# A change to a kernel

A Trainium2 kernel in Tile for eight cores. Each change is traced through the code before it is run; then its result is given, and at the end why.

## The inputs

From the reference program:

~~~python
D_MODEL = 1024
BATCH = 1
SEQ = 256
DEPTH = 1
GRID_W = 64
CTX_LEN = 256
HEAD_DIM = 64
A_HEADS = 8
A_KV_HEADS = 2
A_GROUP = A_HEADS // A_KV_HEADS
WINDOW = 128
BLOCK = 128
A_SCALE = HEAD_DIM ** -0.5
MLA_HEADS = 8
MLA_NOPE = 64
MLA_ROPE = 32
MLA_V = 64
MLA_Q_LORA = 384
MLA_KV_LORA = 256
MLA_SCALE = (MLA_NOPE + MLA_ROPE) ** -0.5
A_Q_W = A_HEADS * HEAD_DIM
A_KV_W = A_KV_HEADS * HEAD_DIM
PROJ_SPLITS = (A_Q_W, A_Q_W + A_KV_W, A_Q_W + 2 * A_KV_W, A_Q_W + 2 * A_KV_W + MLA_Q_LORA,
               A_Q_W + 2 * A_KV_W + MLA_Q_LORA + MLA_KV_LORA)
PROJ_WIDTH = A_Q_W + 2 * A_KV_W + MLA_Q_LORA + MLA_KV_LORA + MLA_ROPE
MIX_WIDTH = A_HEADS * HEAD_DIM + MLA_HEADS * MLA_V
N_EXPERTS = 32
TOP_K = 4
D_FF = 1024
SWIGLU_LIMIT = 7.0
SWIGLU_ALPHA = 1.702
MOE_BLOCK = 256
ROPE_BASE = 10000.0
EPS = 1e-6
NEG_INF = -1e30
kernel_name = 'hybrid_swa_mla_moe_dit_layer'
_drawn_inputs = setup_float32
def setup_float32(seed: int = 0) -> dict:
    key = jax.random.key(0)
    ks = jax.random.split(key, 24)
    f32 = jnp.float32
    L, D = DEPTH, D_MODEL
    def nrm(k, shape, scale):
        return jax.random.normal(k, shape, f32) * scale
    return {
        'x': nrm(ks[0], (BATCH, SEQ, D), 1.0),
        'c': nrm(ks[1], (BATCH, D), 1.0),
        'ctx': nrm(ks[2], (BATCH, CTX_LEN, D), 1.0),
        'c_ctx': nrm(ks[3], (D,), 1.0),
        'w_ada': nrm(ks[4], (L, D, 6 * D), 0.5 * D ** -0.5),
        'b_ada': nrm(ks[5], (L, 6 * D), 0.02),
        'g_mix_pre': 1.0 + nrm(ks[6], (L, D), 0.1),
        'g_mix_post': 1.0 + nrm(ks[7], (L, D), 0.1),
        'w_in': nrm(ks[8], (L, D, PROJ_WIDTH), D ** -0.5),
        'sink': nrm(ks[9], (L, A_HEADS), 1.0),
        'g_q_a': 1.0 + nrm(ks[10], (L, MLA_Q_LORA), 0.1),
        'w_uq': nrm(ks[11], (L, MLA_Q_LORA, MLA_HEADS * (MLA_NOPE + MLA_ROPE)), MLA_Q_LORA ** -0.5),
        'g_kv_a': 1.0 + nrm(ks[12], (L, MLA_KV_LORA), 0.1),
        'w_ukv': nrm(ks[13], (L, MLA_KV_LORA, MLA_HEADS * (MLA_NOPE + MLA_V)), MLA_KV_LORA ** -0.5),
        'w_o': nrm(ks[14], (L, MIX_WIDTH, D), MIX_WIDTH ** -0.5),
        'g_ffn_pre': 1.0 + nrm(ks[15], (L, D), 0.1),
        'g_ffn_post': 1.0 + nrm(ks[16], (L, D), 0.1),
        'w_router': nrm(ks[17], (L, D, N_EXPERTS), D ** -0.5),
        'b_router': nrm(ks[18], (L, N_EXPERTS), 0.01),
        'w_gate_up': nrm(ks[19], (L, N_EXPERTS, D, 2 * D_FF), D ** -0.5),
        'b_gate_up': nrm(ks[20], (L, N_EXPERTS, 2 * D_FF), 0.02),
        'w_down': nrm(ks[21], (L, N_EXPERTS, D_FF, D), D_FF ** -0.5),
        'b_down': nrm(ks[22], (L, N_EXPERTS, D), 0.02),
    }
def setup_float32(seed=0):
    import zlib
    import numpy as np
    out = dict(_drawn_inputs(seed))
    spreads = {}
    factors = {'sink': 8.0, 'b_gate_up': 8.0, 'b_down': 8.0, 'g_q_a': 3.477, 'b_router': 4.927}
    for name, (base, spread) in spreads.items():
        noise = np.random.default_rng([zlib.crc32(name.encode()), seed]).standard_normal(out[name].shape)
        drawn = base * np.exp(spread * noise) if base else spread * noise
        out[name] = jnp.asarray(drawn.astype(out[name].dtype))
    for name, factor in factors.items():
        out[name] = (out[name] * factor).astype(out[name].dtype)
    return out
def setup_inputs():
    return {k: jnp.asarray(v).astype(jnp.bfloat16) for k, v in setup_float32(0).items()}
~~~

## The kernel

This version passes the check below. Parts that the changes do not touch are left out, as marked.

~~~python
import numpy as np
import ml_dtypes
import concourse.bass as bass
from concourse import mybir
ACTF = mybir.ActivationFunctionType
ALU = mybir.AluOpType
AX = mybir.AxisListType
BF = mybir.dt.bfloat16
F32 = mybir.dt.float32
EPS = 1e-6
A_SCALE = 64 ** -0.5
B_SCALE = 96 ** -0.5
GROUPS = [list(range(8))]
CAP = 64
RING = 16
def input_shard_spec():
    r8 = ("core_a", "core_b", "hbm")
    return {
        "x": (None, r8, None),
        "ctx": (None, r8, None),
        "w_ada": (None, None, r8),
        "b_ada": (None, r8),
        "sink": (None, r8),
        "w_uq": (None, None, r8),
        "w_ukv": (None, None, r8),
        "w_gate_up": (None, r8, None, None),
        "b_gate_up": (None, r8, None),
        "w_down": (None, r8, None, None),
        "b_down": (None, r8, None),
    }
def _rope_tables():
    def ang(rot):
        row = np.repeat(np.arange(4, dtype=np.float32), 64)
# ... lines 34 to 44 left out
def _consts():
# ... lines 46 to 49 left out
    m0 = np.where(i[None, :] <= i[:, None], 0.0, -1e30)
    m1 = np.where(i[None, :] >= i[:, None], 0.0, -1e30)
    return np.concatenate([pa, pb, m0, m1, up], axis=1).astype(ml_dtypes.bfloat16)
def _blocks():
    blk = np.zeros((8, 512))
    for r in range(8):
        blk[r, r * 64:(r + 1) * 64] = 1.0
    return blk.astype(ml_dtypes.bfloat16)
def kernel(tc, ins, outs):
    nc = tc.nc
    out = outs[0]
    PE, DVE, ACT, POOL, SP = nc.tensor, nc.vector, nc.scalar, nc.gpsimd, nc.sync
    def sync_dep(later, earlier, why):
        tc.add_manual_dep(later.ins, earlier.ins.name,
                          mybir.DependencyInfo(mybir.DependencyClass.Sync, mybir.DependencyReason.DATA), reason=why)
    def mm(o, l, r, start, stop):
        return PE.matmul(o, l, r, start=start, stop=stop, skip_group_check=True)
    tabs_d = nc.inline_tensor(_rope_tables(), name="rope_tabs")
    cst_d = nc.inline_tensor(_consts(), name="const_mats")
# ... lines 69 to 76 stand in the diff
        return pp.tile([128, 512], F32, name=name, tag="b")
    def bank16(name):
        return pp.tile([128, 1024], BF, name=name, tag="b")
    p1_cm = tc.sbuf_pool(name="ph1", bufs=1)
    p1 = p1_cm.__enter__()
    epst = pool.tile([128, 1], F32, name="epst")
    DVE.memset(epst[:], EPS)
    warm = pool.tile([128, 1], F32, name="warm")
    ACT.activation(warm[:], epst[:], ACTF.Sqrt)
    xt = pool.tile([64, 1024], BF, name="xt")
    wada = p1.tile([128, 8, 768], BF, name="wada")
    wada_src = ins["w_ada"][0].rearrange("(k p) f -> p k f", p=128)
    crow = p1.tile([16, 128], BF, name="crow")
    SP.dma_start(out=xt[0:32, :], in_=ins["x"][0])
    ACT.dma_start(out=xt[32:64, :], in_=ins["ctx"][0])
    SP.dma_start(out=crow[0:8, :], in_=ins["c"][0].rearrange("(k p) -> k p", p=128))
    ACT.dma_start(out=crow[8:16, :], in_=ins["c_ctx"][:].rearrange("(k p) -> k p", p=128))
    for g in range(4):
        SP.dma_start(out=wada[:, 2 * g:2 * g + 2, :], in_=wada_src[:, 2 * g:2 * g + 2, :])
    bada = p1.tile([1, 768], BF, name="bada")
    SP.dma_start(out=bada[:], in_=ins["b_ada"][:, :])
    grow = p1.tile([40, 128], BF, name="grow")
    ofs = 0
    gofs = {}
    for nme, n in (("g_mix_pre", 8), ("g_mix_post", 8), ("g_ffn_pre", 8), ("g_ffn_post", 8), ("g_q_a", 3), ("g_kv_a", 2)):
        gofs[nme] = ofs
        SP.dma_start(out=grow[ofs:ofs + n, :], in_=ins[nme][0].rearrange("(k p) -> k p", p=128))
        ofs += n
    NR = ofs
    pid_sp = SP.partition_id()
    pid_pe = PE.partition_id()
    pid_dve = DVE.partition_id()
    onest = pool.tile([128, 128], BF, name="ones")
    POOL.memset(onest[:], 1.0)
    ones = onest[:]
    idx = pool.tile([128, 128], F32, name="idx")
    POOL.iota(idx[:], [[1, 128]], base=0, channel_multiplier=-1, allow_small_or_imprecise_dtypes=True)
    identt = pool.tile([128, 128], BF, name="ident")
    DVE.tensor_scalar(identt[:], idx[:], 0.0, None, ALU.is_equal)
    ident = identt[:]
    identf = pool.tile([32, 32], F32, name="identf")
# ... lines 118 to 139 stand in the diff
    DVE.scalar_tensor_tensor(junk[:, 512:1024], xt[:, 512:1024], 1.0, xt[:, 512:1024], ALU.mult, ALU.mult, accum_out=ss[:, 1:2])
    s1 = pool.tile([64, 1], F32, name="s1")
    DVE.tensor_tensor(s1[:], ss[:, 0:1], ss[:, 1:2], ALU.add)
    rx = pool.tile([64, 1], F32, name="rx")
# ... lines 144 to 149 stand in the diff
    xmsg = p1.tile([128, 512], BF, name="xmsg")
    DVE.tensor_copy(xmsg[:], xp0[:, 0:512])
    xall = p1.tile([128, 8, 512], BF, name="xall")
    trc = bank16("trc")
    PE.transpose(trc[:, 0:16], crow[:], ident[0:16, 0:16])
# ... lines 155 to 157 left out
    ACT.activation(th[:], ccol[:], ACTF.Tanh, scale=0.5)
    sc = pool.tile([128, 16], BF, name="sc")
    DVE.tensor_scalar(th[:], th[:], 0.5, 0.5, ALU.mult, ALU.add)
# ... lines 161 to 171 stand in the diff
    with tc.collective(replica_groups=GROUPS, shared_outs=[xall[:], mall[:]], sems=2) as cc:
        inc = cc.remote_dma_broadcast_einops(xall[:], xmsg[:], remote_sem=cc.sems[0], repeat="R p f -> S p R f")
# ... lines 174 to 217 stand in the diff
    for k in range(8):
# ... lines 219 to 252 stand in the diff
            src = ins["w_gate_up"][0, e].rearrange("(k p) (g c f) -> c p k g f", p=128, g=2, c=4)[j]
            for g in range(2):
                paced(dst[:, :, g, :], src[:, :, g, :], after)
        else:
            dst = w[:].rearrange("p (k f) -> p k f", k=4)
            src = ins["w_down"][0, e, 512 * (j - 4):512 * (j - 3), :].rearrange("(k p) f -> p k f", p=128)
# ... lines 259 to 294 stand in the diff
    for k in range(8):
        mm(qps[:, 0:256], wq[:, k, :], hT[:, k, 0:256], k == 0, k == 7)
    tq = p2.tile([128, 256], BF, name="tq")
    DVE.tensor_tensor(tq[:], qps[:, 0:256], tab_a, ALU.mult)
# ... lines 299 to 385 stand in the diff
        for i in range(2):
            mm(ssc[:, t:t + 1], sq[:, s0 + i, 128 * (t % 2):128 * (t % 2 + 1)], ones[:, 0:1], i == 0, i == 1)
# ... lines 388 to 480 stand in the diff
        sp_ = bank(f"sp{name}")
        for c in range(8):
            mm(sp_[:, 0:32], ones, s2[:, c, :], c == 0, c == 7)
        return sp_
    def rms_row(sp_, name):
        r = pool.tile([128, 32], F32, name=f"r{name}")
        rsq(r[:], sp_[:, 0:32], 1.0 / 1024)
        return r[:].unsqueeze(1).to_broadcast([128, 8, 32])
# ... lines 489 to 494 stand in the diff
    p2_cm.__exit__(None, None, None)
    p3_cm = tc.sbuf_pool(name="ph3", bufs=1, reuse_waits="tile")
    p3 = p3_cm.__enter__()
    DVE.tensor_tensor(t1[:], t1[:], r_y, ALU.mult)
# ... lines 499 to 517 stand in the diff
    for c in range(8):
        mm(lgps[0:32, 0:32], wr[:, c, :], hhi[:, c, :], False, False)
# ... lines 520 to 526 stand in the diff
        inc = cc.remote_dma_broadcast_einops(hall[:], hmsg[:], remote_sem=cc.sems[0], repeat="R p f -> S p R f")
# ... lines 528 to 538 stand in the diff
    Em = p3.tile([128, 2, 32], F32, name="Em")
    es_ = pool.tile([128, 2], F32, name="es_")
    k4 = pool.tile([128, 2, 4], BF, name="k4")
# ... lines 542 to 547 stand in the diff
    rps = bank("rps")
# ... lines 549 to 564 stand in the diff
            ACT.activation(E[:, j, :], L[:, j, :], ACTF.Exp, bias=nmx[:, j:j + 1], scale=1.0)
            DVE.scalar_tensor_tensor(Em[:, j, :], L[:, j, :], m8[:, j, 3:4], E[:, j, :], ALU.is_ge, ALU.mult, accum_out=es_[:, j:j + 1])
# ... lines 567 to 575 stand in the diff
        for i in range(2):
            c = 2 * c2 + i
            for j in range(2):
                mm(xp[:, 256 * i:256 * (i + 1)], htok[:, j, 128 * c:128 * (c + 1)],
                   sel[:, 4 * j:4 * (j + 1), :].rearrange("p e s -> p (e s)"), j == 0, j == 1)
        o = X[:, 2 * c2:2 * c2 + 2, :].rearrange("p c s -> p (c s)")
        if c2 % 2:
            ACT.copy(o, xp[:])
# ... lines 584 to 586 left out
    selw = p3.tile([128, 8, 2, CAP], BF, name="selw")
    WT = p3.tile([128, 4, 256], BF, name="WT")
    def gate_table():
        for d_ in range(2):
            DVE.tensor_tensor(selw[:, :, d_, :], sel[:],
                              w4[:].rearrange("p j e -> p (j e)").unsqueeze(2).to_broadcast([128, 8, CAP]), ALU.mult)
        for j in range(2):
            wtp = bank16(f"wtp{j}")
            for e in range(4):
                PE.transpose(wtp[:, 128 * e:128 * (e + 1)], selw[:, 4 * j + e, :, :].rearrange("p d s -> p (d s)"), ident)
            DVE.tensor_copy(WT[:, :, 128 * j:128 * (j + 1)], wtp[:, 0:512].rearrange("p (e t) -> p e t", e=4))
    def gate_up(e, h, ac, sfx):
        gp_ = bank(f"gu{sfx}_{h}")
        mm(gp_[:], bgu[:, e, h, :], blk[:], True, False)
        for j in (2 * h, 2 * h + 1):
            w = chunks[(e, j)]
            for k in range(8):
                for g in range(2):
                    for f in range(2):
                        q_ = 4 * g + 2 * (j % 2) + f
                        mm(gp_[:, 64 * q_:64 * (q_ + 1)], w[:, k, g, 128 * f:128 * (f + 1)],
                           X[:, k, CAP * e:CAP * (e + 1)], False, k == 7)
        g1 = p3.tile([128, 256], BF, name=f"g1_{sfx}_{h}", tag="g1", bufs=2)
        DVE.tensor_scalar(g1[:], gp_[:, 0:256], 7.0, None, ALU.min)
        tg = p3.tile([128, 256], BF, name=f"tg_{sfx}_{h}", tag="tg", bufs=2)
        ACT.activation(tg[:], g1[:], ACTF.Tanh, scale=0.851)
        tgs.append(tg)
        l1 = p3.tile([128, 256], BF, name=f"l1_{sfx}_{h}", tag="l1", bufs=2)
        DVE.tensor_scalar(l1[:], gp_[:, 256:512], 7.0, -7.0, ALU.min, ALU.max)
        aa = p3.tile([128, 256], BF, name=f"aa_{sfx}_{h}", tag="aa", bufs=2)
        DVE.scalar_tensor_tensor(aa[:], tg[:], 1.0, g1[:], ALU.add, ALU.mult)
# ... lines 618 to 629 stand in the diff
            gate_up(e, h, ac, f"m{e}")
            more(2)
        if e == 0:
            gate_table()
        yp = bank(f"yp{e}")
        for h in range(2):
            mm(yp[64 * h:64 * (h + 1), :], twos[:, CAP * e:CAP * (e + 1)], bdn[:, 512 * h:512 * (h + 1)], True, False)
        for f in range(8):
            w = chunks[(e, 4 + f // 4)]
            for h in range(2):
                mm(yp[64 * h:64 * (h + 1), :], ac[:, f, :], w[:, f % 4, 512 * h:512 * (h + 1)], False, f == 7)
        more(2)
        ys = p3.tile([128, 512], BF, name=f"ys_{e}", tag="ys", bufs=2)
        ACT.copy(ys[:, 0:256], yp[:, 0:256])
        DVE.tensor_copy(ys[:, 256:512], yp[:, 256:512])
        for c in range(8):
# ... lines 646 to 655 stand in the diff
    DVE.tensor_tensor(t3[:], t3[:], r_f, ALU.mult)
    p3_cm.__exit__(None, None, None)
    p4_cm = tc.sbuf_pool(name="ph4", bufs=1, reuse_waits="tile")
    p4 = p4_cm.__enter__()
    oT = pool.tile([128, 8, 32], BF, name="oT")
    DVE.tensor_tensor(oT[:], t3[:], x2[:], ALU.add)
    op = bank16("op")
    for c in range(8):
        PE.transpose(op[0:32, 128 * c:128 * (c + 1)], oT[:, c, :], ident)
# ... lines 665 to 674 stand in the diff
~~~

## The check

Each version is built for the chip and then run in the instruction-level simulator with its race detector on. The run must end, and the outputs must be finite and agree with the reference within bounds. A version can fail by a data race, a semaphore race, a deadlock, NaN or inf, wrong values, a read of memory that it has not written, or a refusal by the build. The simulator fills memory that was never written with NaN and refuses most reads of bytes that still belong to an earlier tile. Tile gives a tile its slot at its first write; tiles of one tag take their slots in the order in which the code first writes them, while other ready work may be reordered; a deadlock over slots is found when the kernel is built.

## Change 1, to the kernel above

~~~diff
--- before.py
+++ after.py
@@ -69,8 +69,10 @@
     blk_d = nc.inline_tensor(_blocks(), name="block_rows")
     cp = tc.sbuf_pool(name="const", bufs=1)
     pool = cp.__enter__()
-    pp_cm = tc.psum_pool(name="ps", bufs=8)
+    pp_cm = tc.psum_pool(name="ps", bufs=7)
     pp = pp_cm.__enter__()
+    pw_cm = tc.psum_pool(name="psw", bufs=1)
+    pw = pw_cm.__enter__()
     wp_cm = tc.sbuf_pool(name="wring", bufs=RING)
     wp = wp_cm.__enter__()
     def bank(name):
@@ -118,22 +120,29 @@
     POOL.tensor_copy(identf[:], ident[0:32, 0:32])
     iot = pool.tile([128, CAP], F32, name="iot")
     POOL.iota(iot[:], [[1, CAP]], base=-1000, channel_multiplier=0, allow_small_or_imprecise_dtypes=True)
+    sinkf_t = pool.tile([128, 1], F32, name="sinkf")
     own = pool.tile([128, 32], F32, name="own")
     DVE.memset(own[:], 0.0)
     DVE.memset(own[:, bass.ds(pid_dve * 4, 4)], 1.0)
     def rsq(o, i_, scale):
         ACT.activation(o, i_, ACTF.Sqrt, bias=epst[0:o.shape[0], 0:1], scale=scale)
         DVE.reciprocal(o, o)
-    def newton_rsq(o, i_):
-        I32 = mybir.dt.int32
-        v = pool.tile(list(o.shape), F32, name="nr_v")
-        t = pool.tile(list(o.shape), F32, name="nr_t")
-        DVE.tensor_scalar(v[:], i_, EPS, None, ALU.add)
-        DVE.tensor_scalar(o.bitcast(I32), v[:].bitcast(I32), -0.5, 1595932665.0, ALU.mult, ALU.add)
-        for a, b in ((-0.703952253, 1.68191391), (-0.5, 1.5)):
-            DVE.tensor_tensor(t[:], o, o, ALU.mult)
-            DVE.scalar_tensor_tensor(t[:], t[:], a, v[:], ALU.mult, ALU.mult)
-            DVE.scalar_tensor_tensor(o, t[:], b, o, ALU.add, ALU.mult)
+    busy = pw.tile([128, 512], F32, name="busy")
+    fill = pool.tile([128, 256], BF, name="fill")
+    POOL.memset(fill[:], 0.0)
+    def keep_busy(n):
+        for _ in range(n):
+            mm(busy[:, 0:256], fill[:, 0:128], fill[:], True, True)
+    ms_cm = tc.manual_schedule(engines={mybir.EngineType.PE, mybir.EngineType.Activation, mybir.EngineType.DVE, mybir.EngineType.Pool})
+    ms_cm.__enter__()
+    tk = pool.tile([128, 512], BF, name="tk")
+    tv = pool.tile([128, 512], BF, name="tv")
+    va = pool.tile([128, 4, 128], BF, name="va")
+    vb = pool.tile([128, 4, 128], BF, name="vb")
+    POOL.memset(tk[64:128, 256:512], 0.0)
+    POOL.memset(tv[96:128, 256:512], 0.0)
+    POOL.memset(va[:, :, 64:128], 0.0)
+    POOL.memset(vb[:, :, 0:64], 0.0)
     ss = pool.tile([64, 2], F32, name="ss")
     junk = p1.tile([64, 1024], BF, name="junk")
     ACT.activation(junk[:, 0:512], xt[:, 0:512], ACTF.Square, accum_out=ss[:, 0:1])
@@ -144,6 +153,7 @@
     rsq(rx[:], s1[:], 1.0 / 1024)
     xn = p1.tile([64, 1024], BF, name="xn")
     DVE.tensor_scalar(xn[:], xt[:], rx[:, 0:1], None, ALU.mult)
+    keep_busy(15)
     xp0 = bank16("xp0")
     for k in range(8):
         PE.transpose(xp0[:, 64 * k:64 * (k + 1)], xn[:, 128 * k:128 * (k + 1)], ident[0:64, 0:64])
@@ -161,11 +171,13 @@
     DVE.tensor_tensor(sc[:], ccol[:], th[:], ALU.mult)
     mps = bank("mps")
     scv = sc[:].rearrange("p (a k) -> p k a", a=2)
-    for i in range(6):
-        mm(mps[:, 2 * i:2 * i + 2], bada[0:1, 128 * i:128 * (i + 1)], ones[0:1, 0:2], i == 0, False)
     for k in range(8):
         for i in range(6):
-            mm(mps[:, 2 * i:2 * i + 2], wada[:, k, 128 * i:128 * (i + 1)], scv[:, k, :], False, k == 7)
+            mm(mps[:, 2 * i:2 * i + 2], wada[:, k, 128 * i:128 * (i + 1)], scv[:, k, :], k == 0 and i == 0, False)
+        if k % 2:
+            keep_busy(4)
+    for i in range(6):
+        mm(mps[:, 2 * i:2 * i + 2], bada[0:1, 128 * i:128 * (i + 1)], ones[0:1, 0:2], False, True)
     mown = pool.tile([128, 12], F32, name="mown")
     mcopy = DVE.tensor_copy(mown[:], mps[:, 0:12])
     mall = pool.tile([128, 8, 12], F32, name="mall")
@@ -174,44 +186,40 @@
         inc2 = cc.remote_dma_broadcast_einops(mall[:], mown[:], remote_sem=cc.sems[1], repeat="R p f -> S p R f")
         cc.wait_inc(cc.sems[0], inc, acquire=[xall[:]])
         cc.wait_inc(cc.sems[1], inc2, acquire=[mall[:]])
+    def staged(dst, src):
+        sync_dep(SP.dma_start(out=dst, in_=src), mcopy, "after the modulation exchange")
     wi = ins["w_in"][0].rearrange("(k p) f -> p k f", p=128)
     wlat = pool.tile([128, 8, 128], BF, name="wlat")
-    d = SP.dma_start(out=wlat[:], in_=wi[:, :, bass.ds(((pid_sp + 3) % 5) * 128 + 768, 128)])
-    sync_dep(d, mcopy, "after the modulation exchange")
+    staged(wlat[:], wi[:, :, bass.ds(((pid_sp + 3) % 5) * 128 + 768, 128)])
     wk = pool.tile([128, 8, 128], BF, name="wk")
-    SP.dma_start(out=wk[:, :, 0:64], in_=wi[:, :, bass.ds((pid_sp // 4) * 64 + 512, 64)])
+    staged(wk[:, :, 0:64], wi[:, :, bass.ds((pid_sp // 4) * 64 + 512, 64)])
     wq = pool.tile([128, 8, 128], BF, name="wq")
-    SP.dma_start(out=wq[:, :, 0:64], in_=wi[:, :, bass.ds(pid_sp * 64, 64)])
+    staged(wq[:, :, 0:64], wi[:, :, bass.ds(pid_sp * 64, 64)])
     tabs = pool.tile([128, 512], F32, name="tabs")
     tab_a, tab_b = tabs[:, 0:256], tabs[:, 256:512]
-    d = SP.dma_start(out=tabs[:], in_=tabs_d[:])
-    sync_dep(d, mcopy, "after the modulation exchange")
+    staged(tabs[:], tabs_d[:])
     cst = pool.tile([128, 640], BF, name="cst")
-    d = SP.dma_start(out=cst[:], in_=cst_d[:])
-    sync_dep(d, mcopy, "after the modulation exchange")
+    staged(cst[:], cst_d[:])
     pa, pb, m0, m1, upm = [cst[:, 128 * i:128 * (i + 1)] for i in range(5)]
+    wv = pool.tile([128, 8, 128], BF, name="wv")
+    staged(wv[:, :, 0:64], wi[:, :, bass.ds((pid_sp // 4) * 64 + 640, 64)])
+    staged(wv[:, :, 64:96], wi[:, :, 1408:1440])
+    sink = pool.tile([128, 1], BF, name="sink")
+    staged(sink[:], ins["sink"][0:1, 0:1].to_broadcast([128, 1]))
     wukv = pool.tile([128, 2, 128], BF, name="wukv")
-    d = SP.dma_start(out=wukv[:], in_=ins["w_ukv"][0].rearrange("(k p) f -> p k f", p=128))
-    sync_dep(d, mcopy, "after the modulation exchange")
-    sink = pool.tile([128, 1], BF, name="sink")
-    d = SP.dma_start(out=sink[:], in_=ins["sink"][0:1, 0:1].to_broadcast([128, 1]))
-    sync_dep(d, mcopy, "after the modulation exchange")
+    staged(wukv[:], ins["w_ukv"][0].rearrange("(k p) f -> p k f", p=128))
     wuq = pool.tile([128, 3, 128], BF, name="wuq")
-    d = SP.dma_start(out=wuq[:, :, 0:96], in_=ins["w_uq"][0].rearrange("(k p) f -> p k f", p=128))
-    sync_dep(d, mcopy, "after the modulation exchange")
-    sinkf = pool.tile([128, 1], F32, name="sinkf")
-    wv = pool.tile([128, 8, 128], BF, name="wv")
-    SP.dma_start(out=wv[:, :, 0:64], in_=wi[:, :, bass.ds((pid_sp // 4) * 64 + 640, 64)])
-    SP.dma_start(out=wv[:, :, 64:96], in_=wi[:, :, 1408:1440])
+    staged(wuq[:, :, 0:96], ins["w_uq"][0].rearrange("(k p) f -> p k f", p=128))
     trg = bank16("trg")
     PE.transpose(trg[:, 0:NR], grow[0:NR, :], ident[0:NR, 0:NR])
     cols = pool.tile([128, 40], F32, name="cols")
     DVE.tensor_copy(cols[:, 0:NR], trg[:, 0:NR])
+    keep_busy(24)
     mv = mall[:].rearrange("p r (i a) -> p (r i) a", a=2)
     a1 = pool.tile([128, 8, 2], F32, name="a1")
     gm = cols[:, gofs["g_mix_pre"]:gofs["g_mix_pre"] + 8]
+    b1 = pool.tile([128, 8, 2], F32, name="b1")
     DVE.scalar_tensor_tensor(a1[:], mv[:, 8:16, :], 1.0, gm.unsqueeze(2).to_broadcast([128, 8, 2]), ALU.add, ALU.mult)
-    b1 = pool.tile([128, 8, 2], F32, name="b1")
     DVE.tensor_copy(b1[:], mv[:, 0:8, :])
     hT = pool.tile([128, 8, 512], BF, name="hT")
     xv = xall[:].rearrange("p R (k a t) -> p k a R t", k=8, a=2)
@@ -219,34 +227,25 @@
         for h in range(2):
             o = hT[:, k, 256 * h:256 * (h + 1)].rearrange("p (R t) -> p R t", R=8)
             i_ = xv[:, k, h]
-            if h == 1 and k in (2, 4, 6):
-                POOL.tensor_scalar(o, i_, a1[:, k, h:h + 1], b1[:, k, h:h + 1], ALU.mult, ALU.add)
-            elif h == 1:
+            if h == 1 and k not in (2, 5, 7):
                 ACT.activation(o, i_, ACTF.Identity, bias=b1[:, k, h:h + 1], scale=a1[:, k, h:h + 1])
             else:
                 DVE.tensor_scalar(o, i_, a1[:, k, h:h + 1], b1[:, k, h:h + 1], ALU.mult, ALU.add)
     p1_cm.__exit__(None, None, None)
     p2_cm = tc.sbuf_pool(name="ph2", bufs=1, reuse_waits="tile")
     p2 = p2_cm.__enter__()
-    lps = bank("lps")
-    for k in range(8):
-        mm(lps[:, 0:256], wlat[:, k, :], hT[:, k, bass.ds((pid_pe // 5) * 256, 256)], k == 0, k == 7)
-    lown = p2.tile([128, 256], BF, name="lown")
-    lcopy = ACT.copy(lown[:], lps[:, 0:256])
-    lat = p2.tile([128, 8, 256], BF, name="lat")
-    with tc.collective(replica_groups=GROUPS, shared_outs=[lat[:]], sems=1) as cc:
-        inc = cc.remote_dma_broadcast_einops(lat[:], lown[:], remote_sem=cc.sems[0], repeat="R p f -> S p R f")
-        cc.wait_inc(cc.sems[0], inc, acquire=[lat[:]])
     chunks = {}
     stream = []
+    order = [(e, j) for e in range(4) for j in range(6)]
+    nload = [0]
     def paced(dst, src, after):
         d = SP.dma_start(out=dst, in_=src)
         if after is not None:
             sync_dep(d, after, "behind an exchange")
-        if len(stream) >= 3:
-            sync_dep(d, stream[-3], "weight stream pacing")
+        if len(stream) >= 2:
+            sync_dep(d, stream[-2], "weight stream pacing")
         stream.append(d)
-    def load_chunk(e, j, after=None):
+    def load_chunk(e, j, after):
         w = wp.tile([128, 4096], BF, name=f"w{e}_{j}", tag="w")
         if j < 4:
             dst = w[:].rearrange("p (k g f) -> p k g f", k=8, g=2)
@@ -259,36 +258,64 @@
             for g in range(2):
                 paced(dst[:, 2 * g:2 * g + 2, :], src[:, 2 * g:2 * g + 2, :], after)
         chunks[(e, j)] = dst
-    order = [(e, j) for e in range(4) for j in range(6)]
-    load_chunk(*order[0], after=lcopy)
-    load_chunk(*order[1])
+    def more(n, after=None):
+        for _ in range(n):
+            if nload[0] < 24:
+                load_chunk(*order[nload[0]], after)
+                nload[0] += 1
+                after = None
     def small(dst, src):
         d = SP.dma_start(out=dst, in_=src)
         sync_dep(d, stream[-2], "behind the first weights")
+    lps = bank("lps")
+    for k in range(8):
+        mm(lps[:, 0:256], wlat[:, k, :], hT[:, k, bass.ds((pid_pe // 5) * 256, 256)], k == 0, k == 7)
+    lown = p2.tile([128, 256], BF, name="lown")
+    lcopy = ACT.copy(lown[:], lps[:, 0:256])
+    for w in (wk, wq):
+        POOL.tensor_copy(w[:, :, 64:96], w[:, :, 32:64])
+        POOL.tensor_copy(w[:, :, 96:128], w[:, :, 0:32])
+    POOL.tensor_copy(sinkf_t[:], sink[:])
+    lat = p2.tile([128, 8, 256], BF, name="lat")
+    gq = cols[:, gofs["g_q_a"]:gofs["g_q_a"] + 3]
+    gkv = cols[:, gofs["g_kv_a"]:gofs["g_kv_a"] + 2]
+    wuqs = p2.tile([128, 3, 128], BF, name="wuqs")
+    wukvs = p2.tile([128, 2, 128], BF, name="wukvs")
+    with tc.collective(replica_groups=GROUPS, shared_outs=[lat[:]], sems=1) as cc:
+        inc = cc.remote_dma_broadcast_einops(lat[:], lown[:], remote_sem=cc.sems[0], repeat="R p f -> S p R f")
+        POOL.tensor_copy(wv[:, :, 96:112], wv[:, :, 80:96])
+        POOL.tensor_copy(wv[:, :, 112:128], wv[:, :, 64:80])
+        for i in range(2):
+            POOL.tensor_scalar(wukvs[:, i, :], wukv[:, i, :], gkv[:, i:i + 1], None, ALU.mult)
+        POOL.tensor_copy(wuq[:, :, 96:112], wuq[:, :, 80:96])
+        POOL.tensor_copy(wuq[:, :, 112:128], wuq[:, :, 64:80])
+        cc.wait_inc(cc.sems[0], inc, acquire=[lat[:]])
+    for i in range(3):
+        POOL.tensor_scalar(wuqs[:, i, :], wuq[:, i, :], gq[:, i:i + 1], None, ALU.mult)
+    more(1)
+    more(1, lcopy)
     wo = pool.tile([128, 1024], BF, name="wo")
     small(wo[0:64, :], ins["w_o"][0, bass.ds(pid_sp * 64, 64), :])
     small(wo[64:128, :], ins["w_o"][0, bass.ds(pid_sp * 64 + 512, 64), :])
-    load_chunk(*order[2])
+    more(1)
     wr = pool.tile([128, 8, 32], BF, name="wr")
     small(wr[:], ins["w_router"][0].rearrange("(k p) f -> p k f", p=128))
     brow = pool.tile([1, 32], BF, name="brow")
     small(brow[:], ins["b_router"][:, :])
-    load_chunk(*order[3])
-    load_chunk(*order[4])
+    more(1)
     bgu = pool.tile([8, 4, 2, 128], BF, name="bgu")
     bdn = pool.tile([4, 1024], BF, name="bdn")
     blk = pool.tile([8, 512], BF, name="blk")
-    POOL.tensor_copy(sinkf[:], sink[:])
-    for w in (wk, wq):
-        POOL.tensor_copy(w[:, :, 64:96], w[:, :, 32:64])
-        POOL.tensor_copy(w[:, :, 96:128], w[:, :, 0:32])
-    POOL.tensor_copy(wv[:, :, 96:112], wv[:, :, 80:96])
-    POOL.tensor_copy(wv[:, :, 112:128], wv[:, :, 64:80])
+    for e in range(4):
+        for g in range(2):
+            small(bgu[4 * g:4 * g + 4, e], ins["b_gate_up"][0, e, 1024 * g:1024 * (g + 1)].rearrange("(j f p) -> f j p", j=2, f=4))
+    more(1)
+    small(bdn[:], ins["b_down"][0])
+    small(blk[:], blk_d[:])
+    more(1)
     kps = bank("kps")
     for k in range(8):
         mm(kps[:], wk[:, k, :], hT[:, k, :], k == 0, k == 7)
-    tk = p2.tile([128, 512], BF, name="tk")
-    POOL.memset(tk[64:128, 256:512], 0.0)
     DVE.tensor_tensor(tk[:, 0:256], kps[:, 0:256], tab_a, ALU.mult)
     ACT.copy(tk[0:64, 256:512], kps[0:64, 256:512])
     qps = bank("qps")
@@ -299,87 +326,57 @@
     kdps = bank("kdps")
     mm(kdps[:], pa, tk[:], True, True)
     kd = p2.tile([128, 512], BF, name="kd")
-    ACT.copy(kd[:], kdps[:])
-    heads = {}
+    ACT.copy(kd[:, 0:256], kdps[:, 0:256])
+    DVE.tensor_copy(kd[:, 256:512], kdps[:, 256:512])
+    vps = bank("vps")
+    for k in range(2):
+        mm(vps[:], wv[:, k, :], hT[:, k, :], k == 0, False)
     def scores(name, q, kmat, use_sink):
         ps = []
         for j in range(2):
-            s = bank(f"s{name}{j}")
-            mm(s[:], q[:, 128 * j:128 * (j + 1)], kmat[:], True, not use_sink)
+            t = bank(f"s{name}{j}")
+            mm(t[:], q[:, 128 * j:128 * (j + 1)], kmat[:], True, not use_sink)
             if use_sink:
                 if j == 0:
-                    mm(s[:, 128:256], ident, m0, False, True)
+                    mm(t[:, 128:256], ident, m0, False, True)
                 else:
-                    mm(s[:, 0:128], ident, m1, False, True)
-            ps.append(s)
+                    mm(t[:, 0:128], ident, m1, False, True)
+            ps.append(t)
         return ps
-    def softmax(name, ps, scale, scale_ap, use_sink):
-        PT = p2.tile([128, 4, 256], BF, name=f"PT{name}")
-        mxs, nms, Ps, sms = [], [], [], []
-        for j in range(2):
-            mx = p2.tile([128, 1], F32, name=f"mx{name}{j}")
-            nm = p2.tile([128, 1], F32, name=f"nm{name}{j}")
-            DVE.tensor_reduce(mx[:], ps[j][:], AX.X, ALU.max)
-            if use_sink:
-                DVE.tensor_scalar(nm[:], mx[:], scale, sinkf[:, 0:1], ALU.mult, ALU.max)
-                DVE.tensor_scalar(nm[:], nm[:], -1.0, None, ALU.mult)
-                scl = scale
-            else:
-                scl = scale_ap[:, j:j + 1]
-                DVE.tensor_scalar(nm[:], mx[:], scl, -1.0, ALU.mult, ALU.mult)
-            P = p2.tile([128, 512], BF, name=f"P{name}{j}")
-            sm = p2.tile([128, 1], F32, name=f"sm{name}{j}")
-            ACT.activation(P[:], ps[j][:], ACTF.Exp, bias=nm[:, 0:1], scale=scl, accum_out=sm[:])
-            if use_sink:
-                es = p2.tile([128, 1], F32, name=f"es{name}{j}")
-                ACT.activation(es[:], sinkf[:], ACTF.Exp, bias=nm[:, 0:1], scale=1.0)
-                DVE.tensor_tensor(sm[:], sm[:], es[:], ALU.add)
-            DVE.reciprocal(sm[:], sm[:])
-            DVE.tensor_scalar(P[:], P[:], sm[:, 0:1], None, ALU.mult)
-            tp = bank16(f"tp{name}{j}")
-            for t in range(4):
-                PE.transpose(tp[:, 128 * t:128 * (t + 1)], P[:, 128 * t:128 * (t + 1)], ident)
-            tpv = tp[:, 0:512].rearrange("p (t q) -> p t q", t=4)
-            if j == 0:
-                ACT.copy(PT[:, :, 0:128], tpv)
-            else:
-                DVE.tensor_copy(PT[:, :, 128:256], tpv)
-        return PT
     sA = scores("a", tq, kd, True)
-    vps = bank("vps")
-    for k in range(8):
-        mm(vps[:], wv[:, k, :], hT[:, k, :], k == 0, k == 7)
-    PTa = softmax("a", sA, A_SCALE, None, True)
-    tv = p2.tile([128, 512], BF, name="tv")
-    POOL.memset(tv[96:128, 256:512], 0.0)
+    for k in range(2, 8):
+        mm(vps[:], wv[:, k, :], hT[:, k, :], False, k == 7)
+    def small_tiles(name):
+        return [[p2.tile([128, 1], F32, name=f"{n}{name}{j}") for j in range(2)] for n in ("mx", "nm", "sm", "es")]
+    mxA, nmA, smA, esA = small_tiles("a")
+    PA = [p2.tile([128, 512], BF, name=f"Pa{j}") for j in range(2)]
+    sinkf = sinkf_t
+    for j in range(2):
+        DVE.tensor_reduce(mxA[j][:], sA[j][:], AX.X, ALU.max)
+        DVE.tensor_scalar(nmA[j][:], mxA[j][:], A_SCALE, sinkf[:, 0:1], ALU.mult, ALU.max)
+        DVE.tensor_scalar(nmA[j][:], nmA[j][:], -1.0, None, ALU.mult)
+        ACT.activation(PA[j][:], sA[j][:], ACTF.Exp, bias=nmA[j][:, 0:1], scale=A_SCALE, accum_out=smA[j][:])
+        ACT.activation(esA[j][:], sinkf[:], ACTF.Exp, bias=nmA[j][:, 0:1], scale=1.0)
+    sq = p2.tile([128, 8, 256], BF, name="sq")
     DVE.tensor_tensor(tv[:, 0:256], vps[:, 0:256], tab_b, ALU.mult)
     ACT.copy(tv[0:96, 256:512], vps[0:96, 256:512])
+    DVE.tensor_tensor(sq[:, 0:2, :], lat[:, 0:2, :], lat[:, 0:2, :], ALU.mult)
+    DVE.tensor_tensor(smA[0][:], smA[0][:], esA[0][:], ALU.add)
+    DVE.reciprocal(smA[0][:], smA[0][:])
+    DVE.tensor_tensor(sq[:, 5:7, :], lat[:, 5:7, :], lat[:, 5:7, :], ALU.mult)
+    ACT.activation(sq[:, 2:5, :], lat[:, 2:5, :], ACTF.Square)
+    DVE.tensor_scalar(PA[0][:], PA[0][:], smA[0][:, 0:1], None, ALU.mult)
+    DVE.tensor_tensor(smA[1][:], smA[1][:], esA[1][:], ALU.add)
     krps = bank("krps")
     mm(krps[:], pb, tv[:], True, True)
-    kT = p2.tile([128, 512], BF, name="kT")
-    ACT.copy(kT[64:128, :], krps[64:128, :])
     vtp = bank16("vtp")
     for t in range(4):
         PE.transpose(vtp[:, 64 * t:64 * (t + 1)], tv[0:64, 128 * t:128 * (t + 1)], ident[0:64, 0:64])
-    va = p2.tile([128, 4, 128], BF, name="va")
-    vb = p2.tile([128, 4, 128], BF, name="vb")
-    POOL.memset(va[:, :, 64:128], 0.0)
-    POOL.memset(vb[:, :, 0:64], 0.0)
-    DVE.tensor_copy(va[:, :, 0:64], vtp[:, 0:256].rearrange("p (t f) -> p t f", t=4))
-    gq = cols[:, gofs["g_q_a"]:gofs["g_q_a"] + 3]
-    gkv = cols[:, gofs["g_kv_a"]:gofs["g_kv_a"] + 2]
-    wuqs = p2.tile([128, 3, 128], BF, name="wuqs")
-    wukvs = p2.tile([128, 2, 128], BF, name="wukvs")
-    POOL.tensor_copy(wuq[:, :, 96:112], wuq[:, :, 80:96])
-    POOL.tensor_copy(wuq[:, :, 112:128], wuq[:, :, 64:80])
-    for i in range(2):
-        POOL.tensor_scalar(wukvs[:, i, :], wukv[:, i, :], gkv[:, i:i + 1], None, ALU.mult)
-    for i in range(3):
-        POOL.tensor_scalar(wuqs[:, i, :], wuq[:, i, :], gq[:, i:i + 1], None, ALU.mult)
-    sq = p2.tile([128, 8, 256], BF, name="sq")
-    DVE.tensor_tensor(sq[:, 0:2, :], lat[:, 0:2, :], lat[:, 0:2, :], ALU.mult)
-    ACT.activation(sq[:, 5:7, :], lat[:, 5:7, :], ACTF.Square)
-    DVE.tensor_tensor(sq[:, 2:5, :], lat[:, 2:5, :], lat[:, 2:5, :], ALU.mult)
+    kvps = bank("kvps")
+    for t in range(4):
+        s0 = 0 if t < 2 else 5
+        for i in range(2):
+            mm(kvps[:, 128 * t:128 * (t + 1)], lat[:, s0 + i, 128 * (t % 2):128 * (t % 2 + 1)], wukvs[:, i, :], i == 0, i == 1)
     ssc = bank("ssc")
     for t in range(4):
         s0 = 0 if t < 2 else 5
@@ -388,93 +385,122 @@
     for j in range(2):
         for i in range(3):
             mm(ssc[:, 4 + j:5 + j], sq[:, 2 + i, 128 * j:128 * (j + 1)], ones[:, 0:1], i == 0, i == 2)
+    PTA = p2.tile([128, 4, 256], BF, name="PTa")
+    tpA = [bank16(f"tpa{j}") for j in range(2)]
+    for t in range(4):
+        PE.transpose(tpA[0][:, 128 * t:128 * (t + 1)], PA[0][:, 128 * t:128 * (t + 1)], ident)
+    kT = p2.tile([128, 512], BF, name="kT")
+    ACT.copy(kT[64:128, :], krps[64:128, :])
+    ACT.copy(PTA[:, :, 0:128], tpA[0][:, 0:512].rearrange("p (t q) -> p t q", t=4))
     rin = p2.tile([128, 6], F32, name="rin")
-    DVE.tensor_scalar(rin[:, 0:4], ssc[:, 0:4], 1.0 / 256, None, ALU.mult)
-    DVE.tensor_scalar(rin[:, 4:6], ssc[:, 4:6], 1.0 / 384, None, ALU.mult)
     rv = p2.tile([128, 6], F32, name="rv")
-    newton_rsq(rv[:], rin[:])
-    rq = p2.tile([128, 2], F32, name="rq")
-    DVE.tensor_scalar(rq[:], rv[:, 4:6], B_SCALE, None, ALU.mult)
-    kvps = bank("kvps")
+    nt = p2.tile([128, 6], F32, name="nt")
+    I32 = mybir.dt.int32
+    DVE.tensor_scalar(rin[:, 0:4], ssc[:, 0:4], 1.0 / 256, EPS, ALU.mult, ALU.add)
+    DVE.tensor_scalar(rin[:, 4:6], ssc[:, 4:6], 1.0 / 384, EPS, ALU.mult, ALU.add)
+    DVE.reciprocal(smA[1][:], smA[1][:])
+    DVE.tensor_scalar(rv[:].bitcast(I32), rin[:].bitcast(I32), -0.5, 1595932665.0, ALU.mult, ALU.add)
+    DVE.tensor_scalar(PA[1][:], PA[1][:], smA[1][:, 0:1], None, ALU.mult)
+    DVE.tensor_tensor(nt[:], rv[:], rv[:], ALU.mult)
+    DVE.tensor_copy(va[:, :, 0:64], vtp[:, 0:256].rearrange("p (t f) -> p t f", t=4))
+    DVE.scalar_tensor_tensor(nt[:], nt[:], -0.703952253, rin[:], ALU.mult, ALU.mult)
     for t in range(4):
-        s0 = 0 if t < 2 else 5
-        for i in range(2):
-            mm(kvps[:, 128 * t:128 * (t + 1)], lat[:, s0 + i, 128 * (t % 2):128 * (t % 2 + 1)], wukvs[:, i, :], i == 0, i == 1)
+        PE.transpose(tpA[1][:, 128 * t:128 * (t + 1)], PA[1][:, 128 * t:128 * (t + 1)], ident)
     qbps = bank("qbps")
     for i in range(3):
         mm(qbps[:, 0:256], wuqs[:, i, :], lat[:, 2 + i, :], i == 0, i == 2)
+    DVE.scalar_tensor_tensor(rv[:], nt[:], 1.68191391, rv[:], ALU.add, ALU.mult)
+    qb = p2.tile([128, 256], BF, name="qb")
+    DVE.tensor_tensor(nt[:], rv[:], rv[:], ALU.mult)
+    ACT.copy(PTA[:, :, 128:256], tpA[1][:, 0:512].rearrange("p (t q) -> p t q", t=4))
+    DVE.scalar_tensor_tensor(nt[:], nt[:], -0.5, rin[:], ALU.mult, ALU.mult)
+    DVE.scalar_tensor_tensor(rv[:], nt[:], 1.5, rv[:], ALU.add, ALU.mult)
     kvv = kvps[:].rearrange("p (t f) -> p t f", t=4)
     rvb = rv[:, 0:4].unsqueeze(2).to_broadcast([128, 4, 64])
     knt = p2.tile([128, 4, 64], BF, name="knt")
     DVE.tensor_tensor(knt[:], kvv[:, :, 0:64], rvb, ALU.mult)
-    qb = p2.tile([128, 256], BF, name="qb")
     DVE.tensor_tensor(qb[:], qbps[:, 0:256], tab_b, ALU.mult)
+    rq = p2.tile([128, 2], F32, name="rq")
+    DVE.tensor_scalar(rq[:], rv[:, 4:6], B_SCALE, None, ALU.mult)
+    mixps = bank("mixps")
+    for t in range(4):
+        mm(mixps[:, 0:256], va[:, t, :], PTA[:, t, :], t == 0, False)
     ktp = bank16("ktp")
     for t in range(4):
         PE.transpose(ktp[0:64, 128 * t:128 * (t + 1)], knt[:, t, :], ident)
-    ACT.copy(kT[0:64, :], ktp[0:64, 0:512])
+    ACT.copy(kT[0:64, 0:256], ktp[0:64, 0:256])
+    DVE.tensor_copy(kT[0:64, 256:512], ktp[0:64, 256:512])
+    keep_busy(3)
     sB = scores("b", qb, kT, False)
-    PTb = softmax("b", sB, None, rq, False)
+    mxB, nmB, smB, _ = small_tiles("b")
+    PB = [p2.tile([128, 512], BF, name=f"Pb{j}") for j in range(2)]
+    for j in range(2):
+        DVE.tensor_reduce(mxB[j][:], sB[j][:], AX.X, ALU.max)
+        DVE.tensor_scalar(nmB[j][:], mxB[j][:], rq[:, j:j + 1], -1.0, ALU.mult, ALU.mult)
+        ACT.activation(PB[j][:], sB[j][:], ACTF.Exp, bias=nmB[j][:, 0:1], scale=rq[:, j:j + 1], accum_out=smB[j][:])
     DVE.tensor_tensor(vb[:, :, 64:128], kvv[:, :, 64:128], rvb, ALU.mult)
-    mixps = bank("mixps")
-    for i, (v_, P_) in enumerate(((va, PTa), (vb, PTb))):
+    PTB = p2.tile([128, 4, 256], BF, name="PTb")
+    tpB = [bank16(f"tpb{j}") for j in range(2)]
+    keep_busy(14)
+    for j in range(2):
+        DVE.reciprocal(smB[j][:], smB[j][:])
+        DVE.tensor_scalar(PB[j][:], PB[j][:], smB[j][:, 0:1], None, ALU.mult)
         for t in range(4):
-            mm(mixps[:, 0:256], v_[:, t, :], P_[:, t, :], i == 0 and t == 0, i == 1 and t == 3)
+            PE.transpose(tpB[j][:, 128 * t:128 * (t + 1)], PB[j][:, 128 * t:128 * (t + 1)], ident)
+    ACT.copy(PTB[:, :, 0:128], tpB[0][:, 0:512].rearrange("p (t q) -> p t q", t=4))
+    DVE.tensor_copy(PTB[:, :, 128:256], tpB[1][:, 0:512].rearrange("p (t q) -> p t q", t=4))
+    keep_busy(2)
     mixo = p2.tile([128, 256], BF, name="mixo")
-    xcopy = DVE.tensor_copy(mixo[:], mixps[:, 0:256])
-    load_chunk(*order[5], after=xcopy)
-    for e in range(4):
-        for g in range(2):
-            small(bgu[4 * g:4 * g + 4, e], ins["b_gate_up"][0, e, 1024 * g:1024 * (g + 1)].rearrange("(j f p) -> f j p", j=2, f=4))
-    load_chunk(*order[6])
-    small(bdn[:], ins["b_down"][0])
-    small(blk[:], blk_d[:])
-    load_chunk(*order[7])
-    ACT.activation(warm[:], PTb[:, 0, 0:1], ACTF.Sqrt)
+    for j in range(2):
+        for t in range(4):
+            mm(mixps[:, 128 * j:128 * (j + 1)], vb[:, t, :], PTB[:, t, 128 * j:128 * (j + 1)], False, t == 3)
+    DVE.tensor_copy(mixo[:], mixps[:, 0:256])
+    ACT.activation(warm[:], PTB[:, 0, 0:1], ACTF.Sqrt)
     def partials(srcs, name, pl):
         o = pl.tile([128, 8, 8, 32], BF, name=name)
         for i in range(4):
             ov = o[:, :, 2 * i:2 * i + 2, :].rearrange("p s c t -> p c s t")
             sv = srcs[i][:].rearrange("p (c s t) -> p c s t", c=2, s=8)
-            if i % 2:
-                ACT.copy(ov, sv)
+            if i % 2 == 0:
+                done = ACT.copy(ov, sv)
             else:
                 DVE.tensor_copy(ov, sv)
-        return o
-    def reduce_tokens(msg, name, pl):
+        return o, done
+    def reduce_tokens(msg, name, pl, n):
         got = pl.tile([128, 8, 256], BF, name=name)
         with tc.collective(replica_groups=GROUPS, shared_outs=[got[:]], sems=1) as cc:
             inc = cc.remote_dma_broadcast_einops(got[:], msg[:].rearrange("p s c t -> p s (c t)"), remote_sem=cc.sems[0],
                                                  rearrange="R p S f -> S p R f")
             cc.wait_inc(cc.sems[0], inc, acquire=[got[:]])
+        keep_busy(n)
         tot = bank(f"{name}s")
         for r in range(8):
             mm(tot[:, 0:256], ident, got[:, r, :], r == 0, r == 7)
         return tot[:, 0:256].rearrange("p (c t) -> p c t", c=8)
+    keep_busy(2)
     ypp = [bank(f"ypp{i}") for i in range(4)]
     for c in range(8):
         mm(ypp[c // 2][:, 256 * (c % 2):256 * (c % 2 + 1)], wo[:, 128 * c:128 * (c + 1)], mixo[:], c % 2 == 0, True)
-    ymsg = partials(ypp, "ymsg", p2)
-    y3 = reduce_tokens(ymsg, "yin", p2)
+    xop = bank16("xop")
+    for c in range(8):
+        PE.transpose(xop[:, 32 * c:32 * (c + 1)], xt[0:32, 128 * c:128 * (c + 1)], ident[0:32, 0:32])
+    ymsg, ydone = partials(ypp, "ymsg", p2)
+    more(1, ydone)
+    more(2)
+    xT = pool.tile([128, 8, 32], F32, name="xT")
+    ACT.copy(xT[:], xop[:, 0:256].rearrange("p (c t) -> p c t", c=8))
     gp = cols[:, gofs["g_mix_post"]:gofs["g_mix_post"] + 8]
     gf = cols[:, gofs["g_ffn_pre"]:gofs["g_ffn_pre"] + 8]
     gfp = cols[:, gofs["g_ffn_post"]:gofs["g_ffn_post"] + 8]
     gm2 = pool.tile([128, 8], F32, name="gm2")
-    POOL.tensor_tensor(gm2[:], mv[:, 16:24, 0], gp, ALU.mult)
+    DVE.tensor_tensor(gm2[:], mv[:, 16:24, 0], gp, ALU.mult)
     sh3 = pool.tile([128, 8], F32, name="sh3")
-    POOL.tensor_copy(sh3[:], mv[:, 24:32, 0])
+    DVE.tensor_copy(sh3[:], mv[:, 24:32, 0])
     a4 = pool.tile([128, 8], F32, name="a4")
-    POOL.tensor_scalar(a4[:], mv[:, 32:40, 0], 1.0, None, ALU.add)
-    POOL.tensor_tensor(a4[:], a4[:], gf, ALU.mult)
+    DVE.scalar_tensor_tensor(a4[:], mv[:, 32:40, 0], 1.0, gf, ALU.add, ALU.mult)
     gm5 = pool.tile([128, 8], F32, name="gm5")
-    POOL.tensor_tensor(gm5[:], mv[:, 40:48, 0], gfp, ALU.mult)
-    twos = pool.tile([4, 512], BF, name="twos")
-    POOL.tensor_scalar(twos[:], blk[0:4, :], 2.0, None, ALU.mult)
-    xop = bank16("xop")
-    for c in range(8):
-        PE.transpose(xop[:, 32 * c:32 * (c + 1)], xt[0:32, 128 * c:128 * (c + 1)], ident[0:32, 0:32])
-    xT = pool.tile([128, 8, 32], F32, name="xT")
-    ACT.copy(xT[:], xop[:, 0:256].rearrange("p (c t) -> p c t", c=8))
+    DVE.tensor_tensor(gm5[:], mv[:, 40:48, 0], gfp, ALU.mult)
+    y3 = reduce_tokens(ymsg, "yin", p2, 26)
     def sumsq(src3, name):
         s2 = pool.tile([128, 8, 32], BF, name=f"s2{name}")
         ACT.activation(s2[:], src3, ACTF.Square)
@@ -489,6 +515,7 @@
     def bc8(col):
         return col.unsqueeze(2).to_broadcast([128, 8, 32])
     spy = sumsq(y3, "y")
+    keep_busy(8)
     t1 = pool.tile([128, 8, 32], F32, name="t1")
     DVE.tensor_tensor(t1[:], y3, bc8(gm2[:]), ALU.mult)
     r_y = rms_row(spy, "y")
@@ -499,19 +526,18 @@
     x2 = pool.tile([128, 8, 32], F32, name="x2")
     DVE.tensor_tensor(x2[:], t1[:], xT[:], ALU.add)
     spx = sumsq(x2[:], "x")
+    keep_busy(8)
     t2 = p3.tile([128, 8, 32], F32, name="t2")
     DVE.tensor_tensor(t2[:], x2[:], bc8(a4[:]), ALU.mult)
     r_x = rms_row(spx, "x")
+    ACT.activation(warm[:], warm[:], ACTF.Exp)
     DVE.tensor_tensor(t2[:], t2[:], r_x, ALU.mult)
     h2f = p3.tile([128, 8, 32], F32, name="h2f")
-    hadd = DVE.tensor_tensor(h2f[:], t2[:], bc8(sh3[:]), ALU.add)
-    load_chunk(*order[8], after=hadd)
-    for j in range(9, RING):
-        load_chunk(*order[j])
     hmsg = pool.tile([128, 256], BF, name="hmsg")
     hhi = hmsg[:].rearrange("p (t c) -> p c t", c=8)
-    DVE.tensor_copy(hhi, h2f[:])
     hlo = p3.tile([128, 8, 32], BF, name="hlo")
+    DVE.tensor_tensor(hhi, t2[:], bc8(sh3[:]), ALU.add)
+    DVE.tensor_tensor(h2f[:], t2[:], bc8(sh3[:]), ALU.add)
     DVE.tensor_tensor(hlo[:], h2f[:], hhi, ALU.subtract)
     lgps = bank("lgps")
     mm(lgps[0:32, 0:32], brow[0:1, :], ones[0:1, 0:32], True, False)
@@ -520,7 +546,9 @@
     for c in range(8):
         mm(lgps[0:32, 0:32], wr[:, c, :], hlo[:, c, :], False, c == 7)
     lgo = pool.tile([32, 32], F32, name="lgo")
-    DVE.tensor_copy(lgo[:], lgps[0:32, 0:32])
+    lgcopy = DVE.tensor_copy(lgo[:], lgps[0:32, 0:32])
+    more(1, lgcopy)
+    more(RING - nload[0])
     hall = p3.tile([128, 8, 256], BF, name="hall")
     lgT = p3.tile([32, 8, 32], F32, name="lgT")
     with tc.collective(replica_groups=GROUPS, shared_outs=[hall[:], lgT[:]], sems=2) as cc:
@@ -528,11 +556,20 @@
         inc2 = cc.remote_dma_broadcast_einops(lgT[:], lgo[:], remote_sem=cc.sems[1], repeat="R p f -> S p R f")
         cc.wait_inc(cc.sems[0], inc, acquire=[hall[:]])
         cc.wait_inc(cc.sems[1], inc2, acquire=[lgT[:]])
+    twos = pool.tile([4, 512], BF, name="twos")
+    POOL.tensor_scalar(twos[:], blk[0:4, :], 2.0, None, ALU.mult)
+    keep_busy(20)
+    htok = p3.tile([128, 2, 1024], BF, name="htok")
+    hallv = hall[:].rearrange("p r (t c) -> p (r t) c", c=8)
+    hp = [bank16(f"hp{j}") for j in range(2)]
     lps2 = bank("lps2")
     for j in range(2):
         PE.transpose(lps2[:, 32 * j:32 * (j + 1)], lgT[:, 4 * j:4 * (j + 1), :].rearrange("p a b -> p (a b)"), identf[:])
+    for c in range(8):
+        PE.transpose(hp[0][:, 128 * c:128 * (c + 1)], hallv[:, 0:128, c], ident)
     L = pool.tile([128, 2, 32], F32, name="L")
     DVE.tensor_copy(L[:], lps2[:, 0:64].rearrange("p (j e) -> p j e", j=2))
+    ACT.copy(htok[:, 0, :], hp[0][:])
     m8 = pool.tile([128, 2, 8], F32, name="m8")
     nmx = pool.tile([128, 2], F32, name="nmx")
     E = p3.tile([128, 2, 32], F32, name="E")
@@ -542,6 +579,7 @@
     k32 = pool.tile([128, 2, 32], BF, name="k32")
     for j in range(2):
         DVE.max(m8[:, j, :], L[:, j, :])
+    for j in range(2):
         DVE.scalar_tensor_tensor(k32[:, j, :], L[:, j, :], m8[:, j, 3:4], own[:], ALU.is_ge, ALU.mult)
     with nc.allow_low_precision("sum of zeros and ones"):
         DVE.tensor_reduce(k4[:], k32[:].rearrange("p j (r e) -> p j e r", e=4), AX.X, ALU.add)
@@ -549,16 +587,19 @@
     mm(rps[:, 0:4], upm, k4[:, 0, :], True, True)
     mm(rps[:, 4:8], upm, k4[:, 1, :], True, False)
     mm(rps[:, 4:8], ones, k4[:, 0, :], False, True)
+    for c in range(8):
+        PE.transpose(hp[1][:, 128 * c:128 * (c + 1)], hallv[:, 128:256, c], ident)
     pos = pool.tile([128, 8], F32, name="pos")
     DVE.scalar_tensor_tensor(pos[:], k4[:].rearrange("p j e -> p (j e)"), -1000.0, rps[:, 0:8], ALU.mult, ALU.add)
-    htok = p3.tile([128, 2, 1024], BF, name="htok")
-    hallv = hall[:].rearrange("p r (t c) -> p (r t) c", c=8)
-    for j in range(2):
-        hp = bank16(f"hp{j}")
-        for c in range(8):
-            PE.transpose(hp[:, 128 * c:128 * (c + 1)], hallv[:, 128 * j:128 * (j + 1), c], ident)
-        ACT.copy(htok[:, j, :], hp[:])
     w4 = pool.tile([128, 2, 4], F32, name="w4")
+    sel = p3.tile([128, 8, CAP], BF, name="sel")
+    DVE.tensor_tensor(sel[:, 0:4, :], iot[:].unsqueeze(1).to_broadcast([128, 4, CAP]),
+                      pos[:, 0:4].unsqueeze(2).to_broadcast([128, 4, CAP]), ALU.is_equal)
+    ACT.copy(htok[:, 1, 0:512], hp[1][:, 0:512])
+    DVE.tensor_tensor(sel[:, 4:8, :], iot[:].unsqueeze(1).to_broadcast([128, 4, CAP]),
+                      pos[:, 4:8].unsqueeze(2).to_broadcast([128, 4, CAP]), ALU.is_equal)
+    DVE.tensor_copy(htok[:, 1, 512:1024], hp[1][:, 512:1024])
+    ms_cm.__exit__(None, None, None)
     def gates():
         DVE.tensor_scalar(nmx[:], m8[:, :, 0], -1.0, None, ALU.mult)
         for j in range(2):
@@ -567,9 +608,6 @@
         DVE.reciprocal(es_[:], es_[:])
         for j in range(2):
             DVE.tensor_scalar(w4[:, j, :], Em[:, j, bass.ds(pid_dve * 4, 4)], es_[:, j:j + 1], 0.5, ALU.mult, ALU.mult)
-    sel = p3.tile([128, 8, CAP], BF, name="sel")
-    DVE.tensor_tensor(sel[:], iot[:].unsqueeze(1).to_broadcast([128, 8, CAP]),
-                      pos[:].unsqueeze(2).to_broadcast([128, 8, CAP]), ALU.is_equal)
     X = p3.tile([128, 8, 4 * CAP], BF, name="X")
     for c2 in range(4):
         xp = bank(f"xp{c2}")
@@ -618,12 +656,6 @@
         DVE.scalar_tensor_tensor(ac[:, 4 * h:4 * h + 4, :].rearrange("p f s -> p (f s)"), l1[:], 1.0, aa[:], ALU.add, ALU.mult)
     tgs = []
     fps = [bank(f"fps{i}") for i in range(4)]
-    nload = [RING]
-    def more(n):
-        for _ in range(n):
-            if nload[0] < 24:
-                load_chunk(*order[nload[0]])
-                nload[0] += 1
     for e in range(4):
         ac = p3.tile([128, 8, CAP], BF, name=f"ac_{e}", tag="ac", bufs=2)
         for h in range(2):
@@ -646,10 +678,13 @@
             h = c // 4
             mm(fps[c // 2][:, 256 * (c % 2):256 * (c % 2 + 1)], ys[64 * h:64 * (h + 1), 128 * (c % 4):128 * (c % 4 + 1)],
                WT[64 * h:64 * (h + 1), e, :], e == 0 and c % 2 == 0, e == 3)
+    mt_cm = tc.manual_schedule(engines={mybir.EngineType.PE, mybir.EngineType.Activation, mybir.EngineType.DVE})
+    mt_cm.__enter__()
     ACT.activation(warm[:], tgs[-1][:, 0:1], ACTF.Sqrt, bias=epst[:, 0:1], scale=0.0)
-    fo = partials(fps, "fo", p3)
-    f3 = reduce_tokens(fo, "fin", p3)
+    fo, _ = partials(fps, "fo", p3)
+    f3 = reduce_tokens(fo, "fin", p3, 20)
     spf = sumsq(f3, "f")
+    keep_busy(8)
     t3 = pool.tile([128, 8, 32], F32, name="t3")
     DVE.tensor_tensor(t3[:], f3, bc8(gm5[:]), ALU.mult)
     r_f = rms_row(spf, "f")
@@ -665,10 +700,11 @@
     om = p4.tile([32, 1024], BF, name="om")
     DVE.tensor_copy(om[:, 0:512], op[0:32, 0:512])
     ACT.copy(om[:, 512:1024], op[0:32, 512:1024])
+    mt_cm.__exit__(None, None, None)
     oall = p4.tile([32, 8, 1024], BF, name="oall")
     with tc.collective(replica_groups=GROUPS, shared_outs=[oall[:]], sems=1) as cc:
         inc = cc.remote_dma_broadcast_einops(oall[:], om[:], remote_sem=cc.sems[0], repeat="R p f -> S p R f")
         cc.wait_inc(cc.sems[0], inc, acquire=[oall[:]])
     SP.dma_start(out=out[0].rearrange("(r p) d -> p r d", p=32), in_=oall[:])
-    for cm in (p4_cm, wp_cm, pp_cm, cp):
+    for cm in (p4_cm, wp_cm, pw_cm, pp_cm, cp):
         cm.__exit__(None, None, None)
~~~

### Trace

1. The diff in order.
 - PSUM pool "ps" goes from 8 to 7 buffers, and "psw" with one is added.
 - `sinkf_t` is declared early, `newton_rsq` goes, and `busy`, `fill`, `keep_busy` arrive.
 - A manual schedule opens for PE, ACT, DVE and Pool. `tk`, `tv`, `va`, `vb` move to the const pool with their memsets.
 - `mps`: the bias matmuls move last.
 - `staged` loads wait for `mcopy`; `hT` is split between ACT and DVE.
 - The weight stream goes through `more`, paced at `stream[-2]`.
 - Pool copies sit inside the latent collective.
 - Attention is unrolled, with the Newton steps inline.
 - `partials` returns its last ACT copy; the gain tiles move to DVE.
 - Router: `hp` becomes two banks, and `sel` and the `htok` copies are split.
 - The final phase gets a second manual schedule.

2. PSUM capacity. Seven banks plus one is eight, each tile 2 KiB: [128,512] F32 or [128,1024] BF. `busy[:, 0:256]` uses 1 KiB. `fill` is [128,256] BF, written by `POOL.memset(fill[:], 0.0)` before any `keep_busy`. Nothing reads `busy`, its bank is its own, and its writes all come from PE, so it can clear no other group's bits.

3. Does the reordered `mps` group add correctly? At k=0, i=0 start is True and clears the bank's bits. At k=0, i=1..5 start is False on clear columns, which overwrites. At k=1..7 the bits are set and each matmul adds. The last six `bada` matmuls add the bias with K=1. The Trainium skill's PSUM page states this overwrite-when-clear rule. The sum is the old one in another order.

4. Can a fixed PE order starve a "b" slot? The first writes run: kps, qps, kdps, vps, sa0, sa1, krps, vtp, kvps, ssc, tpa0, tpa1, qbps, mixps, ktp, sb0, sb1, tpb0, tpb1, ypp0..3, xop. At krps, the `tv` reads of vps and both Exp reads of sA precede it. At tpa0 the live ones are krps, vtp, kvps, ssc, tpa0: five. At tpa1, `kT[64:128]`, the first PTA copy, `rin` and the `va` copy have been written earlier, leaving kvps and tpa1. At sb1: kvps, mixps, sb0, sb1. At tpb0, `vb` has already read kvps. At xop: four ypp and xop, five. No first write needs a reader placed behind it.

5. Do the fixed engine orders form a cycle around the first softmax? PE at krps needs `tv` from DVE and ACT, both earlier. DVE's `rin` needs ssc, which needs sq parts that DVE and ACT issue earlier. PE's tpa1 needs PA[1], scaled on DVE after `rin`; `rin` does not need tpa1. DVE's `qb` needs qbps, behind tpa1, whose PA[1] came earlier on DVE. ACT's second PTA copy needs tpa1 only. Every edge points backward.

6. Values there. `rin` now holds mean plus EPS, which the old helper added as `v`. The seed and coefficients -0.703952253, 1.68191391, -0.5 and 1.5 are unchanged. `smA[1]` gets esA, then its reciprocal, then scales PA[1] before transposing. `sq` slots 0:2, 5:7 (DVE) and 2:5 (ACT) cover every slot ssc reads.

7. Split groups. vps starts at k=0, pauses after k=1, and resumes with start False while sA uses other banks. mixps starts at va t=0; later vb matmuls add into columns 0:128 and 128:256, all with bits set. kvps and ssc finish each column group before the next start clears bits; data stays.

8. Pool inside the collective. Its copies of `wv`, `wuq` and `wukvs` read staged loads and `cols`, none depending on `lat`. `lown` was copied by ACT before. The `wait_inc` here stands behind its own send and cannot block it. All Pool operands are SBUF. `wuqs` is written after the wait and read by qbps.

9. Weight counts. The `more(1)` calls before `kps` number six, so nload is 6. Then `more(1, ydone)` and `more(2)` give 9, `more(1, lgcopy)` 10, and `more(RING - nload[0])` 16. Each chunk appends two DMAs, so `small` finds `stream[-2]`. In the expert loop, chunk 16 takes chunk 0's slot after `gate_up(0, 0)` has read chunks 0 and 1; chunk 23 is requested after expert 1's first half has read 6 and 7. No load precedes its slot's last reader.

10. MoE PSUM. Four `fps` banks stay live and three rotate among gu, wtp and yp. Each of those is freed by ACT or DVE reads that need no later bank. At e=0: gu 0, gu 1, wtp0; wtp1 waits for gu 0's DVE reads only.

11. Router. `hp[0]`, lps2, rps and `hp[1]` need four banks. `htok[:, 1]` is written in two halves. `sel` halves cover 0:4 and 4:8. `w4` is written in `gates`. `twos` reads `blk`, whose load is earlier. `warm` was written before the Exp reads it.

12. Is there SBUF space? Const growth is 4096 bytes for tk, tv, va, vb and 512 for `fill`, less 64 for the Newton tiles. Rounded to 32 bytes, const is about 46976 (`ccol` and `th` estimated, their lines left out), the ring 131072, phase 3 37888: about 215936. Physical is 229376; minus the full 16 KiB carveout, 212992. The Trainium skill calls that carveout the SWDGE descriptor ring and says HWDGE has no SBUF ring. Every printed plain DMA issues from SP or ACT, but the remote broadcast's issuer is not printed. Whether the carveout binds is undecided: the total fits 224 KiB and exceeds 208 KiB by 2944.

13. Tags. The old `PT` variable held both live heads under different names with bufs=1, so the name distinguishes tiles. The new comprehension names are all distinct; the unused `es` tiles of head b are never written and take no slot.

14. Weighing. No cycle, stale read or bit-clearing fault follows from the printed lines. The one open danger is the space total, which would surface as a build refusal. The riskiest new access is PE's fixed-order tpa1, closed by `DVE.tensor_scalar(PA[1][:], PA[1][:], smA[1][:, 0:1]` standing earlier. The forecast is a pass, with the build's space limit as the main doubt.

Verdict before the run: it passes the check (chance of passing: 66 in 100).

### Result

The version was refused by the build.

~~~text
ValueError: Not enough space for pool "ph3" with 37 kb per partition, max_allocated=0 in MemoryType.SB. There was 34 kb per partition left
Pool allocated at kernel.py:586
~~~

## Why change 1 failed

Another version passed the same check. Against the failing version:

~~~diff
--- before.py
+++ after.py
@@ -12,7 +12,7 @@
 B_SCALE = 96 ** -0.5
 GROUPS = [list(range(8))]
 CAP = 64
-RING = 16
+RING = 15
 def input_shard_spec():
     r8 = ("core_a", "core_b", "hbm")
     return {
~~~

The allocator refuses "ph3" because phase 3 no longer fits beside the constant pool and the weight ring. From the printed shapes, its tiles add up to 37888 bytes per partition, exactly the 37 kb in the message. The ring, `RING = 16` tiles of [128, 4096] BF, takes 131072.

The change moves `tk`, `tv`, `va` and `vb` from `p2` to `pool` (4 × 1024 bytes) and adds `fill` (512), less 64 for the removed Newton tiles: net 4544 bytes that live through every phase. The trace's total of about 46976 for the constants (two tiles estimated) gives about 212,800 − 131072 − 46976, about 34,800 left, the message's 34 kb and about 3,100 short. The passing kernel had about 34,800 + 4544, about 39,300, so about 1,450 spare, which protected the same phase 3 and ring.

The deciding rule is that 16 KiB of the 224 KiB is reserved, leaving 208 KiB. The Trainium skill's SBUF page states it, and the message's figure fits only that limit.

`RING = 15` frees 8192 bytes, so about 43,000 stand against 37888. That is a real cure: `more(RING - nload[0])` follows the constant, and the later loads still come through `more`.

On a chip. The build refuses this version, so no program exists and nothing reaches a chip.

The trace in hindsight. Step 12 failed at its last inference. It had the right sum, "exceeds 208 KiB by 2944", then left it as "Whether the carveout binds is undecided", on the ground that the printed plain DMAs issue from SP or ACT. That HWDGE needs no ring says nothing about whether the reserve is withheld. The SBUF page gives about 208 KiB usable on trn2 with no condition on the DMAs a kernel issues, and the message bears it out.

A back-check was available: with a 208 KiB limit the kernel before the change had only about 1,450 bytes spare, while the constant pool grew by 4544. Moving four tiles out of the phase-scoped `p2` into the pool that outlives it was the deciding fact.

Step 14 then named the space total as the main doubt yet ranked it below a pass. A refusal at build ends the check before any run, whatever the other steps found. Recounted from the printed lines, the six `more(1)` calls, the 16 ring loads and the phase 3 sum hold. Step 10 is wrong at e=0, though without harm: a tile takes its slot at its first write, and the `fps` tiles are first written only after `yp0`, so they hold no bank yet and `wtp1` is not limited to three.

To carry over. When a change moves tiles from a phase pool into a pool that lives for the whole kernel, add up the constants, the ring and the largest phase against 208 KiB per partition. Count the 16 KiB reserve as taken, even if the printed DMAs issue only from SP or ACT.
